# A change to a kernel

A Trainium2 kernel in raw Bass. Each change is traced through the code before it is run; then its result is given, and at the end why.

## The inputs

From the reference program:

~~~python
D_MODEL = 1024
BATCH = 1
SEQ = 1024
DEPTH = 1
GRID_W = 64
CTX_LEN = 256
LN_EPS = 1e-5
DEEPNORM_ALPHA = (2.0 * DEPTH) ** 0.25
DEEPNORM_BETA = (8.0 * DEPTH) ** -0.25
SSD_EXPAND = 2
D_INNER = SSD_EXPAND * D_MODEL
SSD_HEAD_DIM = 64
SSD_HEADS = D_INNER // SSD_HEAD_DIM
SSD_GROUPS = 4
SSD_STATE = 128
SSD_CHUNK = 128
CONV_W = 5
CONV_CH = D_INNER + 2 * SSD_GROUPS * SSD_STATE
ATTN_HEAD_DIM = 64
ATTN_Q_HEADS = 16
ATTN_KV_HEADS = 4
GQA_GROUP = ATTN_Q_HEADS // ATTN_KV_HEADS
ATTN_WIDTH = ATTN_Q_HEADS * ATTN_HEAD_DIM
KV_WIDTH = ATTN_KV_HEADS * ATTN_HEAD_DIM
WINDOW = 128
ATTN_BLOCK = 128
ATTN_SCALE = ATTN_HEAD_DIM ** -0.5
ROPE_BASE = 10000.0
ROPE_AXIS_DIM = ATTN_HEAD_DIM // 2
N_IN = D_INNER + CONV_CH + 2 * SSD_HEADS + ATTN_WIDTH + 2 * KV_WIDTH + 2 * D_MODEL
N_EXPERTS = 16
EXPERT_FF = 1024
CAPACITY_FACTOR = 2
kernel_name = "hybrid_ssd_swa_ecmoe_dit_block"
~~~

The reference program's inputs, by name, type and shape:

~~~text
x: float32 [1, 1024, 1024]
c: float32 [1, 1024]
ctx: float32 [1, 256, 1024]
c_ctx: float32 [1024]
w_ada: float32 [1, 1024, 6144]
b_ada: float32 [1, 6144]
w_in: float32 [1, 1024, 8768]
conv_w: float32 [1, 5, 3072]
conv_b: float32 [1, 3072]
a_log: float32 [1, 2, 32]
dt_bias: float32 [1, 2, 32]
d_skip: float32 [1, 32]
ssd_norm_w: float32 [1, 2048]
attn_sink: float32 [1, 16]
w_ssd_br: float32 [1, 2048, 1024]
w_attn_br: float32 [1, 1024, 1024]
w_o: float32 [1, 1024, 1024]
b_o: float32 [1, 1024]
ln1_g: float32 [1, 1024]
ln1_b: float32 [1, 1024]
w_router: float32 [1, 1024, 16]
w_gate_up: float32 [1, 16, 1024, 2048]
w_down: float32 [1, 16, 1024, 1024]
ln2_g: float32 [1, 1024]
ln2_b: float32 [1, 1024]
~~~

## The kernel

This version passes the check below. Parts that the changes do not touch are left out, as marked.

~~~python
from contextlib import ExitStack
import numpy as np
import concourse.bass as bass
from concourse import mybir
ALU = mybir.AluOpType
ACT = mybir.ActivationFunctionType
AX_X = mybir.AxisListType.X
F32 = mybir.dt.float32
F32R = mybir.dt.float32r
U32 = mybir.dt.uint32
ds = bass.ds
P = 128
D = 1024
KT = D // P
SEQ = 1024
CTX = 256
TOK = CTX + SEQ
NCHUNK = TOK // P
CCHUNK = CTX // P
LCHUNK = SEQ // P
D_INNER = 2048
# ... lines 22 to 24 left out
CONV_CH = D_INNER + 2 * GROUPS * STATE
# ... lines 26 to 28 left out
QH = 16
KVH = 4
HD = 64
GRID_W = 64
WINDOW = 128
FF = 1024
EXPERTS = 16
# ... lines 36 to 47 left out
BLANK = WINDOW
KV_LAT0 = CTX + BLANK
KV_TOK = KV_LAT0 + SEQ + BLANK
def shape_constants():
# ... lines 52 to 64 left out
    near = np.abs(k - P - q) <= WINDOW
# ... lines 66 to 80 left out
class Stage:
# ... lines 82 to 85 left out
    def sem(self, name):
        self.sems.append(self.nc.alloc_semaphore(name=name))
        return self.sems[-1]
# ... lines 89 to 93 left out
        for sem in sems:
# ... lines 95 to 97 left out
    def scratch(self, name, shape):
        return self.nc.dram_tensor(name, shape, F32).ap()
# ... lines 100 to 106 left out
        self.w_in = [s.sem(f"f_w_in{b}") for b in range(2)]
# ... lines 108 to 111 left out
def front_stage(s, hi, lo, first, cond_cols):
    nc = s.nc
    V = nc.vector
    BLOCKS = 2 * D // 512
# ... lines 116 to 118 left out
    with ExitStack() as st:
        ident = own(st, nc, "n_ident", [P, P])
        cond, act_c = own(st, nc, "n_cond", [P, 2, KT]), own(st, nc, "n_act_c", [P, 2, KT])
# ... lines 122 to 131 left out
        cond_in, bias_in, ident_in, silu_done, ones_made = (s.sem(f"n_{n}") for n in ("cond_in", "bias_in", "ident_in", "silu_done", "ones_made"))
        w_in, x_in = [s.sem(f"n_w_in{b}") for b in range(BLOCKS)], [s.sem(f"n_x_in{n}") for n in range(NCHUNK)]
        step, squared, rooted, normed, turned = (s.sem(f"n_{n}") for n in ("step", "squared", "rooted", "normed", "turned"))
# ... lines 135 to 137 left out
        def tokens(n):
            return slice(n * P, n * P + P)
        def load_w(eng, b):
            eng.dma_start(w[:, b], wv[:, :, 512 * b:512 * b + 512]).then_inc(w_in[b], 16)
        def load_x(eng, n):
            src = s.x["ctx"][0, tokens(n), :] if n < CCHUNK else s.x["x"][0, tokens(n - CCHUNK), :]
            eng.dma_start(x[:, n], src).then_inc(x_in[n], 16)
        with nc.Block() as block:
            @block.sync
            def _(sp):
                sp.dma_start(ident[:], s.squares[:, 0:P]).then_inc(ident_in, 16)
# ... lines 149 to 158 stand in the diff
                def keep_row(b):
                    act.wait_ge(rows_made, b + 1)
                    if b >= 2:
                        act.wait_ge(mods_turned, b - 1)
                    nc.scalar.copy(row[:, b % 2], row_ps[:, b % 2]).then_inc(rows_kept, 1)
# ... lines 164 to 166 left out
                def modulate(n):
                    which = 1 if n < CCHUNK else 0
                    act.wait_ge(turned, n + 1)
                    if n >= 2:
                        act.wait_ge(h_lo, n - 1)
# ... lines 172 to 183 stand in the diff
                        keep_row(n // 2)
                act.wait_ge(cols_made, 2)
                for n in range(NCHUNK):
# ... lines 187 to 193 left out
            def _(pe):
                def mods(b):
                    pe.wait_ge(w_in[b], 16)
# ... lines 197 to 264 left out
def project_f_stage(s, cond_cols, mod, hi, lo, first, ahead, xbcF, xbcT, qkH, qkL, gF):
    nc = s.nc
    NX, NQK, NG = CONV_CH // P, (QH + KVH) * HD // P, 2 * D // P
# ... lines 268 to 270 left out
    with ExitStack() as st:
        squares = own(st, nc, "squares", [P, 5, P])
        cos, sin = own(st, nc, "cos", [P, SEQ]), own(st, nc, "sin", [P, SEQ])
        taps = own(st, nc, "conv_taps", [P, NX, CONV_W + 1])
        w, w_in = first.w, first.w_in
# ... lines 276 to 284 left out
        cond, ones = own(st, nc, "f_cond", [P, KT]), own(st, nc, "f_ones", [P, 1])
        ada_w = (qhi[:, 0, 0:D].bitcast(F32), qhi[:, 1, 0:D].bitcast(F32), qlo[:, 0, 0:D].bitcast(F32))
        ada_sum, ada_row = (conv[:, 0, 0:D], conv[:, 1, 0:D]), turned[0:1, 0, 0:D]
# ... lines 288 to 290 left out
        ident, rotate = squares[:, 0, :], squares[:, 4, :]
# ... lines 292 to 294 left out
        conv_step, wide_made = s.sem("f_conv_step"), s.sem("f_wide_made")
        tp_full, tp_free = s.sem("f_tp_full"), s.sem("f_tp_free")
        ctx_turned = s.sem("f_ctx_turned")
# ... lines 298 to 304 stand in the diff
        wide_out = [s.sem(f"f_wide_out{b}") for b in range(2)]
        turned_out = [s.sem(f"f_turned_out{b}") for b in range(2)]
        zeros_made, blanks_out = s.sem("f_zeros_made"), s.sem("f_blanks_out")
        CS = CONV_W + 1
        wv = s.x["w_in"][0].rearrange("(k p) n -> p k n", p=P)
# ... lines 310 to 316 stand in the diff
            w0 = NQ if kind == "k" else 0
            with eng.Fori(0, n // 2) as i:
                for b in range(2):
                    step(2 * i + (f0 + b), b, kind, i + f0 // 2, 2 * i + (w0 + b))
        with nc.Block() as block:
            @block.sync
            def _(sp):
                sp.dma_start(squares[:], s.squares.rearrange("p (a q) -> p a q", q=P)[:, 0:5, :]).then_inc(tables_in, 16)
# ... lines 325 to 327 left out
                sp.dma_start(cond[:], cond_cols).then_inc(cond_in, 16)
                for col, f0, n in ((XBC0, 0, NX), (Q0, NX, NQK)):
                    with sp.Fori(0 if f0 else 1, n // 2) as i:
                        for b in range(2):
                            sp.wait_ge(w_free, 2 * i + (f0 + b + 1))
                            sp.dma_start(w[:, b], wv[:, :, ds(2 * P * i + (col + P * b), P)]).then_inc(w_in[b], 16)
# ... lines 334 to 337 left out
                def store_rest(c):
                    sp.wait_ge(ada_made, c + 1)
                    sp.dma_start(mod[:, (2 + c) * D:(3 + c) * D], ada_row).then_inc(ada_out, 16)
# ... lines 341 to 355 left out
            def _(pe):
# ... lines 357 to 408 left out
                product(NX + NQK, 0, False)
                rotated(NX + NQK - 1, 1)
                product(NX + NQK + 1, 1, False)
                def sum_rest(c):
                    pe.wait_ge(ada_step, KT * c + KT)
                    if c == 0:
                        pe.wait_ge(ones_made, 1)
                        pe.wait_ge(rot_step, 2 * NQK)
                    else:
                        pe.wait_ge(ada_made, c)
                    for half in range(2):
                        mm = nc.tensor.matmul(tp[0:1, 512 * half:512 * half + 512], ones[:], ada_sum[c % 2][:, 512 * half:512 * half + 512], start=True, stop=True)
                    mm.then_inc(ada_summed, 1)
                for n in range(2, NG):
# ... lines 423 to 429 stand in the diff
                act.sem_inc(wide_made, 2)
                act.sem_inc(tp_free, 1)
                act.sem_inc(ctx_turned, 2)
                def split_hi(f, b, turn):
                    act.wait_ge(w_in[b], 16 * turn + 16)
                    act.wait_ge(used, f + 1)
                    nc.scalar.copy(whi[:, b], w[:, b]).then_inc(hi_made, 1)
# ... lines 437 to 501 left out
            def _(dve):
                dve.sem_inc(w_free, 2)
                dve.memset(padded[:], 0.0).then_inc(conv_step, 2 * CS)
                def split_lo(f, b):
                    dve.wait_ge(hi_made, f + 1)
                    nc.vector.tensor_tensor(wlo[:, b], w[:, b], whi[:, b].bitcast(F32), ALU.subtract).then_inc(w_free, 1)
# ... lines 508 to 533 left out
                split_lo(NX + 1, 1)
                split_lo(NX + 2, 0)
# ... lines 536 to 541 left out
                for n in range(1, NQK):
                    split_lo(NX + n + 2, n % 2)
                    rotate_in(NX + n, n % 2, n)
                    keep_lo(n - 1)
                keep_lo(NQK - 1)
                def keep_row(c):
                    dve.wait_ge(ada_summed, c + 1)
# ... lines 549 to 562 stand in the diff
                pool.memset(zeros[:], 0.0).then_inc(zeros_made, 1)
                pool.wait_ge(zeros_made, 1)
                for part in (qkH, qkL):
                    for a in (CTX, KV_LAT0 + SEQ):
                        pool.dma_start(part[QH * HD:, a:a + BLANK].rearrange("(f p) t -> p f t", p=P),
                                       zeros[:].unsqueeze(1).to_broadcast([P, NQK - NQ, BLANK])).then_inc(blanks_out, 16)
                def store(f, b, kind, turn, within):
                    row = within * P
                    rows = slice(row, row + P) if isinstance(row, int) else ds(row, P)
# ... lines 572 to 576 left out
                def store_split(n):
                    b, rows = n % 2, slice(n * P, n * P + P)
                    pool.wait_ge(qk_lo_made, n + 1)
                    for part, kept in ((qkH, qhi), (qkL, qlo)):
                        pool.dma_start(part[rows, KV_LAT0:KV_LAT0 + SEQ], kept[:, b, CTX:TOK].bitcast(F32)).then_inc(qk_out[b], 16)
                        if n >= NQ:
                            pool.dma_start(part[rows, 0:CTX], kept[:, b, 0:CTX].bitcast(F32)).then_inc(qk_out[b], 16)
                pairs(pool, "xbc", store)
                for n in range(NQK):
                    store_split(n)
                def load_part(j):
                    c, k = divmod(j, KT)
                    if j >= 3:
                        pool.wait_ge(ada_step, j - 2)
                    pool.dma_start(ada_w[j % 3], wa[:, k, (2 + c) * D:(3 + c) * D]).then_inc(ada_in[j % 3], 16)
                def clear_sum(c):
                    if c >= 2:
                        pool.wait_ge(ada_summed, c - 1)
# ... lines 595 to 623 stand in the diff
                    pool.wait_ge(qk_out[b], 16 * (NQK + NQK - NQ))
                    pool.wait_ge(wide_out[b], 16 * NX // 2)
                    pool.wait_ge(gate_out[b], 16 * NG // 2)
                    pool.wait_ge(turned_out[b], 16 * NX // 2 + 16)
class Ahead:
    def __init__(self, s, st):
        nc = s.nc
        self.raw = own(st, nc, "t_w_first", [P, KT, KVH * HD + 2 * HEADS])
        self.hi = own(st, nc, "t_w_first_hi", [P, KT, KVH * HD + 2 * HEADS], F32R)
        self.lo = own(st, nc, "t_w_first_lo", [P, KT, KVH * HD + 2 * HEADS], F32R)
        self.loaded, self.hi_made, self.split = s.sem("t_first_in"), s.sem("t_first_hi"), s.sem("t_first_split")
    def load(self, s, sp):
        wv = s.x["w_in"][0].rearrange("(k p) n -> p k n", p=P)
        sp.dma_start(self.raw[:, :, 0:KVH * HD], wv[:, :, V0:V0 + KVH * HD]).then_inc(self.loaded, 16)
        sp.dma_start(self.raw[:, :, KVH * HD:], wv[:, :, DT0:DT0 + 2 * HEADS]).then_inc(self.loaded, 16)
def project_states_stage(s, hi, lo, ahead, zT, vT, xbcT, tabs, cumrow, logrow, before):
# ... lines 640 to 657 left out
    with ExitStack() as st:
# ... lines 659 to 665 left out
        acc, add = bank(st, nc, "t_acc", [P, 4, 512]), bank(st, nc, "t_add", [P, 4, 512])
# ... lines 667 to 679 left out
        w_in = [s.sem(f"t_w_in{b}") for b in range(2)]
# ... lines 681 to 684 left out
        const_in, step, act_done = s.sem("t_const_in"), s.sem("t_step"), s.sem("t_act_done")
# ... lines 686 to 689 left out
        xw_made, added, decayed, made = (s.sem(f"t_{n}") for n in ("xw_made", "added", "decayed", "state_made"))
# ... lines 691 to 704 left out
        with nc.Block() as block:
            @block.sync
            def _(sp):
                def load_w(u):
                    if u >= 3:
                        sp.wait_ge(split_made, u - 2)
                    sp.dma_start(weights(u), wv[:, :, Z0 + ZW * (u - 1):Z0 + ZW * u]).then_inc(w_in[u % 2], 16)
# ... lines 712 to 815 left out
            def _(act):
                def split_hi(u):
                    act.wait_ge(w_in[u % 2], 16 * ((u + 1) // 2))
                    if u >= 2:
                        act.wait_ge(acc_full, tiles_before(u - 1))
                    nc.scalar.copy(parts(u)[0][:, :, 0:ZW], weights(u)).then_inc(hi_made, 1)
# ... lines 822 to 851 left out
            def _(dve):
# ... lines 853 to 858 left out
                def split_lo(u):
                    dve.wait_ge(hi_made, u)
                    V.tensor_tensor(parts(u)[1][:, :, 0:ZW], weights(u), parts(u)[0][:, :, 0:ZW].bitcast(F32), ALU.subtract).then_inc(split_made, 1)
# ... lines 862 to 951 left out
def scan_output_stage(s, xbcT, xbcF, zT, tabs, cumrow, logrow, before, yT):
# ... lines 953 to 955 left out
    LANES = 4
# ... lines 957 to 965 left out
    with ExitStack() as st:
# ... lines 967 to 978 left out
        part, pre = own(st, nc, "y_part", [P, 2, 2, 512]), own(st, nc, "y_pre", [P, 2, 512])
# ... lines 980 to 984 left out
        const_in, own_blank, all_blank, own_ones, diag_made_const = (s.sem(f"y_{n}") for n in ("const_in", "own_blank", "all_blank", "own_ones", "diagonal_made"))
# ... lines 986 to 994 left out
        later = sq[:, 2, :].bitcast(U32).unsqueeze(1).to_broadcast([P, LANES, P])
# ... lines 996 to 1001 left out
        with nc.Block() as block:
# ... lines 1003 to 1188 left out
            def _(pool):
# ... lines 1190 to 1202 left out
                def finish(u):
# ... lines 1204 to 1209 left out
                    nc.gpsimd.tensor_tensor(total[:], part[:, u % 2, 0], pre[:, u % 2], ALU.add).then_inc(sum_step, 1)
# ... lines 1211 to 1223 left out
class Later:
    def __init__(self, s, st):
        nc = s.nc
        KY, KA = D_INNER // P, QH * HD // P
        self.wo = own(st, nc, "l_wo", [P, KT, D])
        flat = self.wo[:].rearrange("p k n -> p (k n)")
        self.y = flat[:, 0:2 * D_INNER].rearrange("p (b n) -> p b n", b=2)
        self.full = flat[:, 2 * D_INNER:3 * D_INNER].rearrange("p (k q) -> p k q", q=P)
# ... lines 1232 to 1247 stand in the diff
def attention_stage(s, later, yT, qkH, qkL, vT, aF):
    nc = s.nc
    V = nc.vector
    KEYS = CTX + 3 * P
    NKT = KEYS // P
    PER_KV = QH // KVH
    G = KVH
    NV = KV_TOK // P
    TOP_HI, TOP_LO = HD, HD + 32
# ... lines 1257 to 1264 left out
    PR, QB = 6, 3
# ... lines 1266 to 1269 left out
    with ExitStack() as st:
        ident = own(st, nc, "a_ident", [P, P])
        sink, negsink = own(st, nc, "a_sink", [P, QH]), own(st, nc, "a_negsink", [P, QH])
        q1, q2 = own(st, nc, "a_q1", [P, QB, QH, P], F32R), own(st, nc, "a_q2", [P, QB, QH, P], F32R)
        k1 = own(st, nc, "a_k1", [P, KVH, KV_TOK], F32R)
# ... lines 1275 to 1291 left out
        const_in, k2_ones, q2_blank, v_ones = (s.sem(f"a_{n}") for n in ("const_in", "k2_ones", "q2_blank", "v_ones"))
        v_in, v_laid = (s.sem(f"a_{n}") for n in ("v_in", "v_laid"))
        near_in, far_in = s.sem("a_near_in"), s.sem("a_far_in")
        q_in = [s.sem(f"a_q_in{j}") for j in range(QB)]
# ... lines 1296 to 1299 left out
        sums_in, with_sink, inverted, inv_out, inv_in = (s.sem(f"a_{n}") for n in ("sums_in", "with_sink", "inverted", "inv_out", "inv_in"))
# ... lines 1301 to 1305 left out
        def key_cols(n, t):
            a = t * P if t < CCHUNK else window(n) + (t - CCHUNK) * P
            return slice(a, a + P)
        START = [None] + [FIRST[m - 1] - (LEAD if m > 1 else LEAD + NKT - 3) for m in range(1, LCHUNK)]
        HEADS_AT = {START[m] + h: (m, h) for m in range(1, LCHUNK) for h in range(QH)}
        TURNS_AT = {START[m] + QH + 1: m for m in range(1, LCHUNK)}
        def edges_before(T):
            return sum(t in EDGES for _, _, t in TILES[0:T])
        def values(part, c, g):
            a = (c * KVH + g) * VW
            return part[:, a:a + P]
# ... lines 1317 to 1342 stand in the diff
                    sp.sem_inc(sp_carrier, 1)
                    sp.wait_ge(top_lo, m + 1)
                    sp.sem_inc(sp_carrier, 1)
                    if m < QB:
                        sp.wait_ge(q2_blank, m + 1)
                    sp.dma_start(q2[TOP_HI:TOP_HI + 1, m % QB].bitcast(F32), thi[:].bitcast(F32)).then_inc(top_in, 16)
                    sp.dma_start(q2[TOP_LO:TOP_LO + 1, m % QB].bitcast(F32), tlo[:].bitcast(F32)).then_inc(top_in, 16)
# ... lines 1350 to 1352 left out
                def gather_sums(n):
                    sp.wait_ge(kept, G * n + G)
                    sp.sem_inc(sp_carrier, 1)
                    if n >= 1:
                        sp.wait_ge(inverted, n)
                        sp.sem_inc(sp_carrier, 1)
                    sp.dma_start(sums[:], cols[HD:HD + 1, n % 2]).then_inc(sums_in, 16)
                def spread_inverse(n):
                    sp.wait_ge(inverted, n + 1)
# ... lines 1362 to 1367 left out
                    sp.dma_start(inverse[:], inv_rows.rearrange("p h -> (p h)").rearrange("(o h q) -> o h q", o=1, q=P).to_broadcast([HD, QH, P])).then_inc(inv_in, 16)
                def store(n):
                    sp.wait_ge(divided, G * n + G)
                    sp.sem_inc(sp_carrier, 1)
                    sp.dma_start(aF[:, n * P:n * P + P].rearrange("(h d) t -> d h t", d=HD), cols[0:HD, n % 2]).then_inc(cols_out, 16)
                load_k(slice(0, KEYS), near_in)
                load_q(0)
                for j, m in enumerate((0, 1, LCHUNK - 1)):
                    sp.dma_start(mask[:, j], s.masks[m]).then_inc(const_in, 16)
                sp.dma_start(ident[:], s.squares[:, 0:P]).then_inc(const_in, 16)
                sp.dma_start(sink[:], s.x["attn_sink"].to_broadcast([P, QH])).then_inc(const_in, 16)
                sp.dma_start(sink_col[:], s.x["attn_sink"].rearrange("o h -> h o")).then_inc(const_in, 16)
                sp.dma_start(edge[:], s.edges[1].rearrange("p (e q) -> p e q", e=2)).then_inc(const_in, 16)
                sp.dma_start(vraw.rearrange("p (c g) d -> p c (g d)", g=KVH), vT.rearrange("(c p) n -> p c n", p=P)).then_inc(v_in, 16)
                load_k(slice(KEYS, KV_TOK), far_in)
# ... lines 1383 to 1385 left out
                for n in range(LCHUNK):
                    if n >= 1:
# ... lines 1388 to 1395 stand in the diff
                    if n >= 1:
                        store(n - 1)
# ... lines 1398 to 1403 left out
            def _(pe):
                def row_scores(m, h):
                    g, j, i = h // PER_KV, m % QB, QH * m + h
                    if h == 0:
                        pe.wait_ge(q_in[j], 80 * (m // QB) + 48)
                        if m < QB:
                            pe.wait_ge(q2_blank, m + 1)
                        if m == 1:
                            pe.wait_ge(far_in, 48)
# ... lines 1413 to 1466 left out
            def _(act):
# ... lines 1468 to 1481 left out
                def keep(group):
                    n, g = group // G, group % G
                    act.wait_ge(tiles_summed, ENDS[group] + 1)
# ... lines 1485 to 1490 stand in the diff
                act.wait_ge(const_in, CONSTS)
                top_parts(0)
# ... lines 1493 to 1500 left out
            def _(dve):
                def maximum(m, h):
                    i = QH * m + h
# ... lines 1504 to 1509 left out
                def negate(m):
                    dve.wait_ge(maxed, QH * m + QH)
# ... lines 1512 to 1545 left out
                for T in range(LAST):
# ... lines 1547 to 1549 left out
                    if T in HEADS_AT:
                        m, h = HEADS_AT[T]
                        maximum(m, h)
                        if h == QH - 1:
# ... lines 1554 to 1563 left out
            @block.gpsimd
            def _(pool):
                G_ = nc.gpsimd
# ... lines 1567 to 1572 stand in the diff
    HALF = SEQ // 2
    TILES = HALF // P
    KY, KA = D_INNER // P, QH * HD // P
    KW = KY + KA
    with ExitStack() as st:
        ident, normw, y, full, a, w = later.ident, later.normw, later.y, later.full, later.a, later.w
# ... lines 1579 to 1582 left out
        gates = own(st, nc, "b_gates", [P, 2, 2, HALF])
        m = own(st, nc, "b_m", [P, 2, HALF])
        part = own(st, nc, "b_part", [P, HALF])
# ... lines 1586 to 1594 stand in the diff
            "y_free", "squared", "rooted", "step", "scaled", "turned", "full_made"))
        y_split, a_hi, a_split = s.sem("b_y_hi"), s.sem("b_a_hi"), s.sem("b_a_split")
        y_lo, w_hi, w_split, used, m_made, m_step = (s.sem(f"b_{n}") for n in ("y_lo", "w_hi", "w_split", "used", "m_made", "m_step"))
        FT = D // P
        def cut(start, size):
            return slice(start, start + size) if isinstance(start, int) else ds(start, size)
        ssd_v = s.x["w_ssd_br"][0].rearrange("(k p) n -> p k n", p=P)
        attn_v = s.x["w_attn_br"][0].rearrange("(k p) n -> p k n", p=P)
        with nc.Block() as block:
            @block.sync
            def _(sp):
                def load_weights(f, b, half, col):
                    if not isinstance(f, int) or f > 0:
                        sp.wait_ge(w_split, f + 1)
                        sp.sem_inc(carrier, 1)
                        sp.dma_start(w[:, 0:KY], ssd_v[:, :, cut(col, P)]).then_inc(w_in, 16)
                        sp.dma_start(w[:, KY:KW], attn_v[:, :, cut(col, P)]).then_inc(w_in, 16)
                    sp.wait_ge(m_made, f + 1)
                    sp.sem_inc(carrier, 1)
                    for j in range(2):
                        sp.dma_start(gates[:, b, j], gF[cut(col + j * D, P), half * HALF:half * HALF + HALF]).then_inc(gates_in[b], 16)
                for half in range(2):
                    if half:
                        load_weights(FT, 0, 1, 0)
                    for n in range(half * TILES, half * TILES + TILES):
                        if n >= 2:
                            sp.wait_ge(y_free, n + 1)
                            sp.dma_start(y[:, n % 2], yT[n * P:n * P + P, :]).then_inc(y_in[n % 2], 16)
                        sp.wait_ge(a_split, n + 1)
# ... lines 1624 to 1642 stand in the diff
                        act.wait_ge(scaled, n - 1)
                    nc.scalar.activation(dump[:], y[:, n % 2], ACT.Square, accum_out=ssq[:, n % 2:n % 2 + 1]).then_inc(squared, 1)
# ... lines 1645 to 1651 stand in the diff
                    t0 = half * TILES
                    norm(t0)
                    norm(t0 + 1)
                    for n in range(t0, t0 + TILES):
                        cols = slice((n - t0) * P, (n - t0) * P + P)
                        act.wait_ge(a_in[n % 2], 16 * (n // 2) + 16)
                        nc.scalar.copy(hi[:, KY:KW, cols], a[:, n % 2]).then_inc(a_hi, 1)
                        act.wait_ge(full_made, n + 1)
                        nc.scalar.copy(hi[:, 0:KY, cols], full[:]).then_inc(y_split, 1)
                        if n + 2 < t0 + TILES:
                            norm(n + 2)
                        if n == t0 + 1:
                            split_hi(half * FT, 0)
                    with act.Fori(0, FT // 2 - 1) as i:
                        for b in range(2):
                            split_hi(2 * i + (half * FT + b + 1), 1 - b)
                    split_hi(half * FT + FT - 1, 1)
            @block.vector
            def _(dve):
                dve.sem_inc(y_free, 2)
                dve.sem_inc(a_split, 2)
# ... lines 1673 to 1675 left out
                def split_lo(f, b):
                    dve.wait_ge(w_hi, f + 1)
                    V.tensor_tensor(wlo[:, b], w[:], whi[:, b].bitcast(F32), ALU.subtract).then_inc(w_split, 1)
# ... lines 1679 to 1764 left out
def residual_stage(s, later, mod, mF, h2T, affT, moe):
# ... lines 1766 to 1770 left out
    with ExitStack() as st:
        ident = own(st, nc, "r_ident", [P, P])
# ... lines 1773 to 1788 left out
        const_in, rows_in, w_hi, w_split = s.sem("r_const_in"), s.sem("r_rows_in"), s.sem("r_w_hi"), s.sem("r_w_split")
# ... lines 1790 to 1792 left out
        rows_made, x_scaled, base_made, gated, y_made, step = (s.sem(f"r_{n}") for n in ("rows_made", "x_scaled", "base_made", "gated", "y_made", "step"))
# ... lines 1794 to 1798 left out
        with nc.Block() as block:
            @block.sync
            def _(sp):
# ... lines 1802 to 1805 left out
                def load_x(n):
                    if n >= 2:
                        sp.wait_ge(x_scaled, n - 1)
                    sp.dma_start(x[:, n % 2], s.x["x"][0, n * P:n * P + P, :]).then_inc(x_in[n % 2], 16)
# ... lines 1810 to 1873 left out
            def _(act):
                def split_hi(n):
                    act.wait_ge(m_in[n % 2], 16 * (n // 2) + 16)
                    if n >= 2:
                        act.wait_ge(multiplied, n - 1)
                    nc.scalar.copy(mhi[:, n % 2], m[:, n % 2]).then_inc(m_hi, 1)
# ... lines 1880 to 1912 left out
                for n in range(4):
                    act.wait_ge(later.wo_in[n], 16)
                    nc.scalar.copy(whi[:, :, WP * n:WP * n + WP], w[:, :, WP * n:WP * n + WP]).then_inc(w_hi, 1)
                    if n == 0:
# ... lines 1917 to 1924 stand in the diff
                    if n + 2 < LCHUNK:
                        split_hi(n + 2)
# ... lines 1927 to 1943 left out
            def _(dve):
# ... lines 1945 to 1950 left out
                def split_lo(n):
                    dve.wait_ge(m_hi, n + 1)
                    if n >= 2:
                        dve.wait_ge(multiplied, n - 1)
                    V.tensor_tensor(mlo[:, n % 2], m[:, n % 2], mhi[:, n % 2].bitcast(F32), ALU.subtract).then_inc(m_split, 1)
# ... lines 1956 to 1982 left out
                    V.tensor_copy(logits[:, n, :], tp[:, 0, 0:EXPERTS]).then_inc(logits_kept, 1)
                for n in range(4):
# ... lines 1985 to 1992 stand in the diff
                for n in range(LCHUNK):
                    first_norm(n)
                    if n >= 2:
                        keep_logits(n - 2)
                    if n + 2 < LCHUNK:
                        split_lo(n + 2)
# ... lines 1999 to 2031 left out
def expert_stage(s, mod, affT, h2T, moe):
# ... lines 2033 to 2035 left out
    RAW, SPLIT = 8, 4
# ... lines 2037 to 2040 left out
    HALF = SEQ // 2
    RB = 3
    with ExitStack() as st:
        ident, reverse = own(st, nc, "e_ident", [P, P]), own(st, nc, "e_reverse", [P, P])
# ... lines 2045 to 2049 left out
        first, far, gap, token_f = (own(st, nc, f"e_{n}", [P, EXPERTS]) for n in ("first", "far", "gap", "token_f"))
# ... lines 2051 to 2065 left out
        const_in, round_step, listed = s.sem("e_const_in"), s.sem("e_round_step"), s.sem("e_listed")
# ... lines 2067 to 2069 left out
        w_in = [s.sem(f"e_w_in{j}") for j in range(RAW)]
# ... lines 2071 to 2076 left out
        silu_made, a_made, a_turned, a_hi, a_split, y_made = (s.sem(f"e_{n}") for n in (
# ... lines 2078 to 2325 left out
def output_stage(s, moe):
# ... lines 2327 to 2330 left out
    with ExitStack() as st:
# ... lines 2332 to 2338 left out
        measured, step, squared, rooted, shifted, normed, gained, made, stored = (s.sem(f"o_{n}") for n in (
# ... lines 2340 to 2403 left out
def program(nc, inputs, out, constants):
    with ExitStack() as ctx:
        s = Stage(nc, inputs, out, ctx)
        s.squares, s.cosine, s.sine, s.masks, s.edges, s.lanes = (constants[n] for n in ("squares", "cosine", "sine", "masks", "edges", "lanes"))
        cond_cols, mod = s.scratch("cond_cols", [P, KT]), s.scratch("mod", [1, 6 * D])
        xbcF, xbcT = s.scratch("xbcF", [CONV_CH, TOK]), s.scratch("xbcT", [TOK, CONV_CH])
        qkH, qkL = s.scratch("qkH", [(QH + KVH) * HD, KV_TOK]), s.scratch("qkL", [(QH + KVH) * HD, KV_TOK])
# ... lines 2411 to 2414 left out
        before = s.scratch("before", [2, LCHUNK, STATE, D_INNER])
        yT = s.scratch("yT", [SEQ, D_INNER])
# ... lines 2417 to 2430 left out
        with ExitStack() as st:
            later = Later(s, st)
# ... lines 2433 to 2441 left out
def kernel(**inputs):
# ... lines 2443 to 2446 left out
    for name in NAMES:
        a = np.ascontiguousarray(inputs[name])
        arrays[f"in_{name}"] = a
        tensors[name] = nc.dram_tensor(f"in_{name}", a.shape, mybir.dt.from_np(a.dtype), kind="ExternalInput").ap()
# ... lines 2451 to 2454 left out
    tensors["taps"] = nc.dram_tensor("in_taps", taps.shape, F32, kind="ExternalInput").ap()
    normw = np.ascontiguousarray(np.asarray(inputs["ssd_norm_w"]).reshape(D_INNER // P, P).T)
    arrays["in_normw"] = normw
    tensors["normw"] = nc.dram_tensor("in_normw", normw.shape, F32, kind="ExternalInput").ap()
# ... lines 2459 to 2463 left out
~~~

## The check

Each version is built for the chip and then run in the instruction-level simulator with its race detector on. The run must end, and the outputs must be finite and agree with the reference within bounds. A version can fail by a data race, a semaphore race, a deadlock, NaN or inf, wrong values, a read of memory that it has not written, or a refusal by the build. The simulator fills memory that was never written with NaN and refuses most reads of bytes that still belong to an earlier tile. The race detector takes semaphore waits and drains, with what follows from them, as order. Queue order serves between TensorE's matmuls and transposes, except in the row-tile case below; on another engine it does not order a compute instruction's write after an earlier compute instruction's read, whatever the distance. It also counts as data races, when nothing orders them, two engines on one PSUM bank and 32-partition quadrant, reads included; two matmuls from different row tiles of one tiling mode into one bank and quadrant; and two Pool instructions in which different Q7 cores both read or both write the same 16 partitions, the cores being counted from each operand's start partition. A wait on an engine's compute instruction covers its earlier compute instructions. Most reads of SBUF or PSUM bytes last written under another tensor's name are refused, padding included.

## Change 1, to the kernel above

~~~diff
--- before.py
+++ after.py
@@ -149,10 +149,10 @@
                 sp.dma_start(cond[:, 0, :], s.x["c"][0].rearrange("(p k) -> p k", k=KT)).then_inc(cond_in, 16)
                 sp.dma_start(cond[:, 1, :], s.x["c_ctx"].rearrange("(p k) -> p k", k=KT)).then_inc(cond_in, 16)
                 sp.dma_start(bias[:], s.x["b_ada"][:, 0:2 * D]).then_inc(bias_in, 16)
-                load_w(sp, 0)
-                load_w(sp, 2)
-                for n in range(1, NCHUNK, 2):
-                    load_x(sp, n)
+                for b, tiles in enumerate(((0, 1), (2, 3), (4, 5, 6), (7, 8, 9))):
+                    load_w(sp, b)
+                    for n in tiles:
+                        load_x(sp, n)
                 first.load(s, sp)
             @block.scalar
             def _(act):
@@ -172,12 +172,8 @@
                     for k in range(ON_ACT):
                         nc.scalar.activation(h[:, n % 2, k, :], tp[:, n % TR, k, :], ACT.Identity,
                                              scale=colm[:, 1, which, k:k + 1], bias=colm[:, 0, which, k:k + 1]).then_inc(h_made, 1)
-                load_w(act, 1)
                 act.wait_ge(cond_in, 32)
                 nc.scalar.activation(act_c[:], cond[:], ACT.Silu).then_inc(silu_done, 1)
-                load_w(act, 3)
-                for n in range(0, NCHUNK, 2):
-                    load_x(act, n)
                 for n in range(NCHUNK):
                     take_root(n)
                     if n % 2 and n // 2 < BLOCKS:
@@ -298,7 +294,7 @@
         cond_in, ones_made, ada_in = s.sem("f_cond_in"), s.sem("f_ones_made"), [s.sem(f"f_ada_in{b}") for b in range(3)]
         gate_out = [s.sem(f"f_gate_out{b}") for b in range(2)]
         ada_blank, ada_bias_in = s.sem("f_ada_blank"), s.sem("f_ada_bias_in")
-        ada_scaled, ada_step, ada_summed, ada_made, ada_out = (s.sem(f"f_ada_{n}") for n in ("scaled", "step", "summed", "made", "out"))
+        ada_step, ada_summed, ada_made, ada_out = (s.sem(f"f_ada_{n}") for n in ("step", "summed", "made", "out"))
         rot_step = s.sem("f_rot_step")
         qk_hi_made, qk_lo_made = s.sem("f_qk_hi_made"), s.sem("f_qk_lo_made")
         qk_out = [s.sem(f"f_qk_out{b}") for b in range(2)]
@@ -310,7 +306,8 @@
         NF = NX + NQK + NG
         REST = 4
         PARTS = REST * KT
-        SUM_AFTER = {5: 0, 9: 1, 13: 2}
+        SUM_AFTER = {4: 0, 7: 1, 10: 2, 13: 3}
+        PER_GATE = 3
         wa = s.x["w_ada"][0].rearrange("(p k) n -> p k n", k=KT)
         def pairs(eng, kind, step):
             f0, n = {"xbc": (0, NX), "q": (NX, NQ), "k": (NX + NQ, NQK - NQ), "gate": (NX + NQK, NG - 2)}[kind]
@@ -423,7 +420,6 @@
                     product(NX + NQK + n, n % 2, False)
                     if n in SUM_AFTER:
                         sum_rest(SUM_AFTER[n])
-                sum_rest(REST - 1)
             @block.scalar
             def _(act):
                 act.sem_inc(acc_free, 2)
@@ -549,14 +545,25 @@
                     if c:
                         dve.wait_ge(ada_out, 16 * c)
                     nc.vector.tensor_copy(ada_row, tp[0:1, :]).then_inc(ada_made, 1)
+                def add_part(j):
+                    c, k = divmod(j, KT)
+                    dve.wait_ge(ada_in[j % 3], 16 * (j // 3) + 16)
+                    if k == 0:
+                        dve.wait_ge(ada_bias_in, 16 * c + 16)
+                    dve.wait_ge(ada_step, j)
+                    nc.vector.scalar_tensor_tensor(ada_sum[c % 2], ada_w[j % 3], cond[:, k:k + 1], ada_sum[c % 2],
+                                                   ALU.mult, ALU.add).then_inc(ada_step, 1)
                 nc.vector.memset(ones[:], 1.0).then_inc(ones_made, 1)
-                for n in range(2, NG):
-                    split_lo(NX + NQK + n, n % 2)
+                dve.wait_ge(cond_in, 16)
+                for n in range(NG):
+                    if n >= 2:
+                        split_lo(NX + NQK + n, n % 2)
+                    for j in range(PER_GATE * n, min(PER_GATE * n + PER_GATE, PARTS)):
+                        add_part(j)
                     if n - 1 in SUM_AFTER:
                         keep_row(SUM_AFTER[n - 1])
                 dve.wait_ge(ahead.hi_made, 1)
                 nc.vector.tensor_tensor(ahead.lo[:], ahead.raw[:], ahead.hi[:].bitcast(F32), ALU.subtract).then_inc(ahead.split, 1)
-                keep_row(REST - 1)
             @block.gpsimd
             def _(pool):
                 s.credit(pool, turned_out)
@@ -595,29 +602,15 @@
                     nc.gpsimd.memset(ada_sum[c % 2], 0.0).then_inc(ada_blank, 1)
                     pool.wait_ge(ada_blank, c + 1)
                     pool.dma_start(ada_sum[c % 2][0:1], s.x["b_ada"][:, (2 + c) * D:(3 + c) * D]).then_inc(ada_bias_in, 16)
-                def add_part(j):
-                    c, k = divmod(j, KT)
-                    pool.wait_ge(ada_in[j % 3], 16 * (j // 3) + 16)
-                    nc.gpsimd.tensor_scalar(ada_w[j % 3], ada_w[j % 3], cond[:, k:k + 1], None, ALU.mult).then_inc(ada_scaled, 1)
-                    pool.wait_ge(ada_scaled, j + 1)
-                    if k == 0:
-                        pool.wait_ge(ada_bias_in, 16 * c + 16)
-                    pool.wait_ge(ada_step, j)
-                    nc.gpsimd.tensor_tensor(ada_sum[c % 2], ada_sum[c % 2], ada_w[j % 3], ALU.add).then_inc(ada_step, 1)
                 for b in range(2):
                     pool.wait_ge(qk_out[b], 16 * (NQK + NQK - NQ))
                     pool.wait_ge(turned_out[b], 16 * NX // 2 + 16)
                 pool.wait_ge(rot_step, 2 * NQK)
-                pool.wait_ge(cond_in, 16)
                 clear_sum(0)
-                for j in range(2):
+                for j in range(PARTS):
                     load_part(j)
-                for j in range(PARTS):
-                    if j + 2 < PARTS:
-                        load_part(j + 2)
-                    if j % KT == 4 and j // KT + 1 < REST:
+                    if j % KT == 2 and j // KT + 1 < REST:
                         clear_sum(j // KT + 1)
-                    add_part(j)
                 pool.wait_ge(ada_out, 16 * REST)
                 pool.wait_ge(blanks_out, 64)
                 for b in range(2):
@@ -1232,16 +1225,19 @@
         self.a = flat[:, 3 * D_INNER:4 * D_INNER].rearrange("p (b k q) -> p b k q", b=2, q=P)
         self.ident, self.normw = own(st, nc, "l_ident", [P, P]), own(st, nc, "l_normw", [P, KY])
         self.w = own(st, nc, "l_w", [P, KY + KA, P])
-        self.const_in, self.w_in, self.wo_in = s.sem("l_const_in"), s.sem("l_w_in"), [s.sem(f"l_wo_in{j}") for j in range(4)]
-        self.y_in = [s.sem(f"l_y_in{j}") for j in range(2)]
-    def load_branch(self, s, sp, yT):
+        self.const_in, self.w_first, self.wo_in = s.sem("l_const_in"), s.sem("l_w_first"), [s.sem(f"l_wo_in{j}") for j in range(4)]
+        self.y_first = [s.sem(f"l_y_first{j}") for j in range(2)]
+    def load_branch(self, s, eng, yT, part):
         KY = D_INNER // P
-        sp.dma_start(self.ident[:], s.squares[:, 0:P]).then_inc(self.const_in, 16)
-        sp.dma_start(self.normw[:], s.x["normw"]).then_inc(self.const_in, 16)
-        for n in range(2):
-            sp.dma_start(self.y[:, n], yT[n * P:n * P + P, :]).then_inc(self.y_in[n], 16)
-        sp.dma_start(self.w[:, 0:KY], s.x["w_ssd_br"][0].rearrange("(k p) n -> p k n", p=P)[:, :, 0:P]).then_inc(self.w_in, 16)
-        sp.dma_start(self.w[:, KY:], s.x["w_attn_br"][0].rearrange("(k p) n -> p k n", p=P)[:, :, 0:P]).then_inc(self.w_in, 16)
+        if part == 0:
+            eng.dma_start(self.ident[:], s.squares[:, 0:P]).then_inc(self.const_in, 16)
+            eng.dma_start(self.normw[:], s.x["normw"]).then_inc(self.const_in, 16)
+        if part < 2:
+            eng.dma_start(self.y[:, part], yT[part * P:part * P + P, :]).then_inc(self.y_first[part], 16)
+        if part == 2:
+            eng.dma_start(self.w[:, 0:KY], s.x["w_ssd_br"][0].rearrange("(k p) n -> p k n", p=P)[:, :, 0:P]).then_inc(self.w_first, 16)
+        if part == 3:
+            eng.dma_start(self.w[:, KY:], s.x["w_attn_br"][0].rearrange("(k p) n -> p k n", p=P)[:, :, 0:P]).then_inc(self.w_first, 16)
     def load_wo(self, s, eng, j):
         WP = D // 4
         eng.dma_start(self.wo[:, :, WP * j:WP * j + WP], s.x["w_o"][0].rearrange("(k p) n -> p k n", p=P)[:, :, WP * j:WP * j + WP]).then_inc(self.wo_in[j], 16)
@@ -1317,26 +1313,28 @@
         def columns(part, a, b):
             return part[:, 0:NV * KVH * VW].rearrange("p (c d) -> p c d", d=VW)[:, :, a:b]
         with nc.Block() as block:
+            kH = qkH[QH * HD:, :].rearrange("(g d) t -> d g t", d=HD)
+            kL = qkL[QH * HD:, :].rearrange("(g d) t -> d g t", d=HD)
+            qH = qkH[0:QH * HD, :].rearrange("(h d) t -> d h t", d=HD)
+            qL = qkL[0:QH * HD, :].rearrange("(h d) t -> d h t", d=HD)
+            low, high = slice(0, HD), slice(HD, P)
+            def q_cols(m):
+                return slice(KV_LAT0 + m * P, KV_LAT0 + m * P + P)
             @block.sync
             def _(sp):
-                kH = qkH[QH * HD:, :].rearrange("(g d) t -> d g t", d=HD)
-                kL = qkL[QH * HD:, :].rearrange("(g d) t -> d g t", d=HD)
-                qH = qkH[0:QH * HD, :].rearrange("(h d) t -> d h t", d=HD)
-                qL = qkL[0:QH * HD, :].rearrange("(h d) t -> d h t", d=HD)
-                low, high = slice(0, HD), slice(HD, P)
                 def load_k(cols_, sem):
                     sp.dma_start(k1[low, :, cols_].bitcast(F32), kH[:, :, cols_]).then_inc(sem, 16)
-                    sp.dma_start(k1[high, :, cols_].bitcast(F32), kH[:, :, cols_]).then_inc(sem, 16)
                     sp.dma_start(k2[low, :, cols_].bitcast(F32), kL[:, :, cols_]).then_inc(sem, 16)
                 def load_q(m):
-                    j, at = m % QB, slice(KV_LAT0 + m * P, KV_LAT0 + m * P + P)
+                    j, at = m % QB, q_cols(m)
                     if m >= QB:
                         sp.wait_ge(b_made, FIRST[m - QB + 1])
                         sp.sem_inc(sp_carrier, 1)
                         for row in (TOP_HI, TOP_LO):
                             sp.dma_start(q2[row:row + 1, j].bitcast(F32), s.masks[1:2, 0:QH // 2, 0:CTX]).then_inc(q_in[j], 16)
                     sp.dma_start(q1[low, j].bitcast(F32), qH[:, :, at]).then_inc(q_in[j], 16)
-                    sp.dma_start(q1[high, j].bitcast(F32), qL[:, :, at]).then_inc(q_in[j], 16)
+                    if m >= QB:
+                        sp.dma_start(q1[high, j].bitcast(F32), qL[:, :, at]).then_inc(q_in[j], 16)
                     sp.dma_start(q2[low, j].bitcast(F32), qH[:, :, at]).then_inc(q_in[j], 16)
                 def load_top(m):
                     sp.wait_ge(top_hi, m + 1)
@@ -1388,8 +1386,6 @@
                         gather_sums(n - 1)
                         if n + 2 < LCHUNK:
                             load_q(n + 2)
-                        if n == 3:
-                            later.load_branch(s, sp, yT)
                         spread_inverse(n - 1)
                     if n + 1 < LCHUNK:
                         load_top(n + 1)
@@ -1485,6 +1481,12 @@
                     if n >= 2 and g == 0:
                         act.wait_ge(cols_out, 16 * n - 16)
                     nc.scalar.copy(cols[:, n % 2, PER_KV * g:PER_KV * g + PER_KV], c_ps[:, group % 2]).then_inc(kept, 1)
+                near, far = slice(0, KEYS), slice(KEYS, KV_TOK)
+                act.dma_start(k1[high, :, near].bitcast(F32), kH[:, :, near]).then_inc(near_in, 16)
+                act.dma_start(q1[high, 0].bitcast(F32), qL[:, :, q_cols(0)]).then_inc(q_in[0], 16)
+                act.dma_start(k1[high, :, far].bitcast(F32), kH[:, :, far]).then_inc(far_in, 16)
+                for m in range(1, QB):
+                    act.dma_start(q1[high, m].bitcast(F32), qL[:, :, q_cols(m)]).then_inc(q_in[m], 16)
                 act.wait_ge(v_in, 16)
                 act.wait_ge(v_ones, 1)
                 nc.scalar.copy(columns(v, 0, HD), vraw).then_inc(v_laid, 1)
@@ -1567,6 +1569,9 @@
                 G_.memset(k2[HD:P].bitcast(F32), 1.0).then_inc(k2_ones, 1)
                 for j in range(QB):
                     G_.memset(q2[HD:P, j].bitcast(F32), 0.0).then_inc(q2_blank, 1)
+                for part in range(4):
+                    pool.wait_ge(inverted, part + 3)
+                    later.load_branch(s, pool, yT, part)
 def branch_stage(s, later, yT, aF, gF, mF):
     nc = s.nc
     V = nc.vector
@@ -1586,9 +1591,9 @@
         tp = bank(st, nc, "b_tp", [P, KY, P])
         acc = bank(st, nc, "b_acc", [P, 2, 2, 512])
         carrier = s.sem("b_carrier")
-        const_in, w_in = later.const_in, later.w_in
+        const_in, w_in = later.const_in, s.sem("b_w_in")
         a_in = [s.sem(f"b_a_in{j}") for j in range(2)]
-        y_in = later.y_in
+        y_in = [s.sem(f"b_y_in{j}") for j in range(2)]
         gates_in = [s.sem(f"b_gates_in{j}") for j in range(2)]
         m_out = [s.sem(f"b_m_out{j}") for j in range(2)]
         y_free, squared, rooted, step, scaled, turned, full_made = (s.sem(f"b_{n}") for n in (
@@ -1624,19 +1629,20 @@
                         sp.dma_start(a[:, n % 2], aF[:, n * P:n * P + P].rearrange("(k p) t -> p k t", p=P)).then_inc(a_in[n % 2], 16)
                         if n == 1:
                             load_weights(0, 0, 0, 0)
-                    if half:
-                        sp.wait_ge(y_lo, LCHUNK)
-                        sp.wait_ge(a_split, LCHUNK + 2)
-                        for j in range(4):
-                            later.load_wo(s, sp, j)
-                    with sp.Fori(0, FT // 2 - 1) as i:
-                        for b in range(2):
-                            load_weights(2 * i + (half * FT + b + 1), 1 - b, half, 2 * P * i + P * (b + 1))
-                    load_weights(half * FT + FT - 1, 1, half, D - P)
+                    for f in range(1, FT):
+                        load_weights(half * FT + f, f % 2, half, P * f)
+                        if half and f in (2, 3, 4, 5):
+                            if f == 2:
+                                sp.wait_ge(y_lo, LCHUNK)
+                                sp.wait_ge(a_split, LCHUNK + 2)
+                            later.load_wo(s, sp, f - 2)
             @block.scalar
             def _(act):
                 def norm(n):
-                    act.wait_ge(y_in[n % 2], 16 * (n // 2) + 16)
+                    if n < 2:
+                        act.wait_ge(later.y_first[n], 16)
+                    else:
+                        act.wait_ge(y_in[n % 2], 16 * (n // 2))
                     if n >= 1:
                         act.wait_ge(squared, n)
                     if n >= 2:
@@ -1645,7 +1651,10 @@
                     act.wait_ge(step, 2 * n + 2)
                     nc.scalar.activation(root[:, n % 2:n % 2 + 1], mean[:, n % 2:n % 2 + 1], ACT.Sqrt).then_inc(rooted, 1)
                 def split_hi(f, b):
-                    act.wait_ge(w_in, 32 * f + 32)
+                    if isinstance(f, int) and f == 0:
+                        act.wait_ge(later.w_first, 32)
+                    else:
+                        act.wait_ge(w_in, 32 * f)
                     act.wait_ge(used, f + 1)
                     nc.scalar.copy(whi[:, b], w[:]).then_inc(w_hi, 1)
                 for half in range(2):
@@ -1917,8 +1926,8 @@
                         for j, row in ((G1, mod[0:1, 2 * D:3 * D]), (B_O, s.x["b_o"]), (LN_G, s.x["ln1_g"]), (LN_B, s.x["ln1_b"]),
                                        (SC2, mod[0:1, 4 * D:5 * D]), (SH2, mod[0:1, 3 * D:4 * D])):
                             act.dma_start(rowv[:, j], row.to_broadcast([P, D])).then_inc(rows_in, 16)
-                    if n < 2:
-                        split_hi(n)
+                for n in range(2):
+                    split_hi(n)
                 for n in range(2):
                     scale_x(n)
                 for n in range(LCHUNK):
@@ -1985,8 +1994,8 @@
                     dve.wait_ge(w_hi, n + 1)
                     V.tensor_tensor(wlo[:, :, WP * n:WP * n + WP], w[:, :, WP * n:WP * n + WP], whi[:, :, WP * n:WP * n + WP].bitcast(F32),
                                     ALU.subtract).then_inc(w_split, 1)
-                    if n < 2:
-                        split_lo(n)
+                for n in range(2):
+                    split_lo(n)
                 dve.wait_ge(rows_in, 16 * 6)
                 V.tensor_scalar(rowv[:, SC2], rowv[:, SC2], 1.0, None, ALU.add).then_inc(rows_made, 1)
                 V.tensor_tensor(rowv[:, B_O], rowv[:, B_O], rowv[:, G1], ALU.mult).then_inc(rows_made, 1)
~~~

### Trace

1. Hunks in order.
- Front stage: all `w[:, b]` and `x[:, n]` loads go to the sync queue; the ACT copies of them go.
- Projection: `ada_scaled` is dropped, and `SUM_AFTER` becomes `{4: 0, 7: 1, 10: 2, 13: 3}` with `PER_GATE = 3`. PE loses the trailing `sum_rest(REST - 1)`. `add_part` moves from Pool to DVE, three parts per gate tile, as one fused op. Pool now only loads parts into three `ada_w` slots and clears `ada_sum`.
- `Later`: `w_in`/`y_in` become `w_first`/`y_first`, and the loads are cut into four parts.
- - Attention: the k1 high halves and the first QB q1 high halves are loaded from ACT; `load_branch` is called from Pool after waits on `inverted`.
- Branch: own `w_in`, `y_in`; the weight loop is unrolled; the `wo` loads are interleaved.
- Residual: `split_hi`/`split_lo` move behind the four `wo` pieces.

2. Front stage. `for b, tiles in enumerate(((0, 1), (2, 3), (4, 5, 6), (7, 8, 9)))` gives blocks 0..3 and tiles 0..9, each once; `BLOCKS` is 2048/512 = 4, `NCHUNK` is 10. Each load has its own semaphore, `w_in[b]` or `x_in[n]`, and its own slice, and `load_w` and `load_x` hold no wait. Dropping the ACT loads leaves no count short.

3. Legality of the new DVE operation. `scalar_tensor_tensor(ada_sum, ada_w, cond[:, k:k+1], ada_sum, mult, add)` has two SBUF inputs starting at partition 0 and a [P, 1] scalar at partition 0, so the quadrant hang described by the Trainium skill's VectorE page does not arise. Output equals in1 exactly, element by element. `cond` is covered by `dve.wait_ge(cond_in, 16)`, the bias row by `ada_bias_in` at `k == 0`, and each earlier addition by `ada_step, j`. Reuse of an `ada_w` slot is held by `pool.wait_ge(ada_step, j - 2)`: part 3 waits for `ada_step` 1, that is part 0. Data ordering here closes.

4. Progress of the new DVE/Pool/PE triangle, Pool first. Pool runs `for j in range(PARTS): load_part(j)` and, when `j % KT == 2 and j // KT + 1 < REST`, `clear_sum(j // KT + 1)`.
- j = 0, 1, 2: loads issue; at j = 2, `clear_sum(1)`, which has no `ada_summed` wait because c < 2.
- j = 3: waits for `ada_step` 1. j = 9: waits for 7. j = 10: waits for 8, then loads part 10.
- Still in trip j = 10: 10 % 8 = 2 and 10 // 8 + 1 = 2 < 4, so `clear_sum(2)` runs. Its line `pool.wait_ge(ada_summed, c - 1)` waits for `ada_summed` 1.
Pool therefore cannot issue `load_part(11)` before the first `sum_rest`.

5. DVE. The parts of trip n are `range(3n, min(3n + 3, 32))`.
- n = 0: parts 0, 1, 2. n = 1: parts 3, 4, 5. Neither trip has a split.
- n = 2: `split_lo(NX + NQK + 2, 0)`, then parts 6, 7, 8; `ada_step` reaches 9.
- n = 3: `split_lo(NX + NQK + 3, 1)`, then parts 9, 10, 11.
Part 11 waits for `ada_in[11 % 3]`, that is `ada_in[2]`, at 16·3 + 16 = 64. The loads of that slot are parts 2, 5, 8, 11, so 64 needs the load of part 11. Could an increment from elsewhere supply it? The only printed increment of `ada_in` is in `load_part`, so the wait is met only after step 4's `clear_sum(2)` lets Pool through.

6. PE. `ada_summed` is incremented in `sum_rest`, called for c = 0 after `product(NX + NQK + n, n % 2, False)` at n = 4, by `if n in SUM_AFTER`. Its own waits (`ada_step` 8, `ones_made`, `rot_step`) are all met by then. What remains is whether product 4 can run. The body of `product` is left out. The weight's low part `wlo[:, 0]` for tile NX + NQK + 4 is written by `split_lo(NX + NQK + 4, 0)`, which DVE issues at n = 4, after trip n = 3 with part 11. Tiles 0 and 1 were split before the gate loop, by `split_lo(NX + n + 2, n % 2)` up to n = NQK − 1, so no earlier call splits gate tile 4. A product that uses `wlo` must wait for that split; one that did not would read a stale low half and race with DVE.

7. The circle is then:
- DVE at `add_part(11)` waits for Pool's load of part 11;
- Pool at `clear_sum(2)` waits for `ada_summed` 1 from PE;
- PE at product 4 waits for DVE's split of gate tile 4, behind `add_part(11)`.
Could a different schedule break it? Each engine's instructions here sit in one program order, and nothing depends on timing. In the version before, Pool did the additions itself, so DVE's splits went on and PE reached its sum; that freedom is gone. The sync queue's weight load does not help: it waits on `w_free`, and a load makes no split.

8. Later places, briefly.
- Attention: ACT adds one increment to `near_in`, `far_in` and each first `q_in[j]`; sync adds two, so 48 stays, as in `pe.wait_ge(q_in[j], 80 * (m // QB) + 48)` and `far_in, 48`. For m ≥ QB sync issues five, 80 more.
- Pool's `load_branch` waits for `inverted` 3..6 of an eventual 8, which is reachable.
- Branch weights: `load_weights` increments `w_in` by 32 for every f > 0, and `split_hi` waits for `32 * f`; f = 1 needs 32, f = 8 needs 256, f = 15 needs 480, while f = 0 takes `w_first` 32. Buffer `f % 2` and column `P * f` equal the old loop's values. `y_in` for n = 2 needs 16, one load.
- `load_wo` covers j = 0..3 at f = 2..5 behind the same `y_lo` and `a_split` waits, which stand before the first `wo` write.
- Residual: act splits all `wo` pieces with waits on `wo_in` only, and dve follows `w_hi`; no circle is visible.

9. Weighing. Only the projection stage shows a fault, and it is met on every schedule: DVE stops at part 11, Pool after loading part 10, PE before gate product 4. It rests on one unseen line, the wait in `product` for the low half; without that wait a data race would appear instead. No earlier race shows in the changed lines, the additions being ordered as in step 3. The forecast is a deadlock.

Verdict before the run: it deadlocks (chance of passing: 4 in 100).

### Result

The version deadlocked.

~~~text
DeadlockException: Deadlock detected!
simulate(): machine quiescent with 6 timeline(s) still parked — deadlock:
  Core 0: DVE waits for PL, PL waits for PE, PE waits for DVE.
  The program has branches, so an instruction said to be still to come may never run.
  Core 0: DVE is stuck at I-2785 (EventSemaphore, just before kernel.py:554): f_ada_in2 (Sem154) is 48 and must be >= 64. PL I-3006 (DMACopy, kernel.py:598) would add 16, but comes 2 instructions after I-3002, where PL is stuck; 6 more instructions would add to it.
  Core 0: PL is stuck at I-3002 (Memset, kernel.py:602): f_ada_summed (Sem160) is 0 and must be >= 1. PE I-1717 (Matmult, kernel.py:417) would add 1, but comes 51 instructions after I-1664, where PE is stuck; 3 more instructions would add to it.
  Core 0: PE is stuck at I-1664 (EventSemaphore, just before kernel.py:365): f_w_free (Sem142) is 40 and must be >= 41. DVE I-2788 (TensorTensor, kernel.py:503) would add 1, but comes 2 instructions after I-2785, where DVE is stuck; 11 more instructions would add to it.
  Core 0: SP is stuck at I-648 (DMACopy, kernel.py:340): f_w_free (Sem142) is 40 and must be >= 41. DVE I-2788 (TensorTensor, kernel.py:503) would add 1, but comes 2 instructions after I-2785, where DVE is stuck; 11 more instructions would add to it.
  Core 0: ACT is stuck at I-2518 (EventSemaphore, just before kernel.py:466): f_w_used (Sem143) is 40 and must be >= 41. PE I-1712 (Matmult, kernel.py:365) would add 1, but comes 48 instructions after I-1664, where PE is stuck; 11 more instructions would add to it.
~~~

## Trying a fix

Step 7 names this circle: DVE's f_ada_in2 48 against 64 is part 11, PL's f_ada_summed 0 against 1 is clear_sum(2), PE's f_w_free 40 against 41 is gate tile 4. clear_sum(3) must likewise follow load_part(20), so j % KT must be 4.

~~~diff
--- before.py
+++ after.py
@@ -610,5 +610,5 @@
                 for j in range(PARTS):
                     load_part(j)
-                    if j % KT == 2 and j // KT + 1 < REST:
+                    if j % KT == 4 and j // KT + 1 < REST:
                         clear_sum(j // KT + 1)
                 pool.wait_ge(ada_out, 16 * REST)
~~~

Clears follow loads 4, 12 and 20. Splits 4 and 7 need only parts 11 and 20, so PE reaches both sums; parts 16 and 24 come later. Each next bias increment now also follows DVE's previous bias wait: load 4 needs ada_step 2, load 12 needs 10, load 20 needs 18. The main risk is the left-out placement of store_rest against the new SUM_AFTER, or a later fault that the deadlock hid. Chance of passing: 85 in 100.

The patched version passed the check.

The run confirms that the new place of the clears ends the deadlock; it tested nothing on a chip. The patch cures the fault. Each of the later clears and bias loads is issued two parts later; `clear_sum(0)` stays where it was. "`j % KT` must be 4" is false: 4 is the earliest place, and by the printed waits 5 to 7 would break the circle too. The forecast's worry about `store_rest` was a guess at left-out lines.

## Why change 1 failed

The rule is the code's own: each engine takes its instructions in program order, so no wait may need work queued behind its own consumer. In the kernel before the change Pool did the additions itself. In DVE's gate loop the splits of gate tiles 2 to 6 then stood before `keep_row(0)`, the first wait there that needed Pool's additions, and PE's first sum came after product 5.

An increment that a wait did not count is safe when it is ordered after that wait, or after the increments that the wait counted. At j = 2 the second bias DMA was ordered after neither, but DVE's bias wait before part 0 was already met: DVE had waited for `load_part(0)`, which follows the first bias DMA on Pool's queue. In the patched version the second bias DMA follows `load_part(4)`, which waits for `ada_step` 2, and so for DVE's wait before part 0.

A chip would hang too: the Trainium skill's page on debugging hangs lists unsatisfiable semaphore waits as a cause.

The trace in hindsight. The forecast was right by the right cause: steps 4 to 7. Step 6 rested on `product`'s left-out body; the message settles it, with PE waiting for `w_free` 41.

Step 3 holds here, "the bias row by `ada_bias_in` at `k == 0`" and "Data ordering here closes" included. So step 9's "No earlier race shows in the changed lines" holds too. No run reported a race there. The patched version orders the second bias DMA after DVE's first bias wait as well, as the try's forecast counted. Formerly Pool's own `add_part(0)` waited for the bias before `clear_sum(1)`.

To carry over. When additions move from the loading engine to another one, run the loads, the clears and the consumer's other duties trip by trip, to see that no wait needs work queued behind its own consumer. Check also whether two DMAs on one semaphore lost the wait that stood between them.
